# A change to a kernel

A Trainium2 kernel in raw Bass. Each change is traced through the code before it is run; then its result is given, and at the end why.

## The inputs

From the reference program:

~~~python
D_MODEL = 1024
BATCH = 1
SEQ = 256
DEPTH = 2
N_A_LAYERS = DEPTH // 2
N_B_LAYERS = DEPTH - N_A_LAYERS
EPS = 1e-6
N_ADA = 6
MLSTM_HEADS = 4
MLSTM_QK_DIM = D_MODEL // (2 * MLSTM_HEADS)
MLSTM_V_DIM = D_MODEL // MLSTM_HEADS
MLSTM_CHUNK = 64
GATE_SOFTCAP = 15.0
MLSTM_QK_W = MLSTM_HEADS * MLSTM_QK_DIM
MLSTM_V_W = MLSTM_HEADS * MLSTM_V_DIM
MLSTM_PROJ = 2 * MLSTM_QK_W + MLSTM_V_W + D_MODEL + 2 * MLSTM_HEADS
FOX_HEADS = 8
FOX_HEAD_DIM = D_MODEL // FOX_HEADS
Q_BLOCK = 128
PEER_HEADS = 8
PEER_KEYS = 128
PEER_EXPERTS = PEER_KEYS * PEER_KEYS
PEER_QUERY_DIM = 256
PEER_HALF = PEER_QUERY_DIM // 2
PEER_TOPK = 16
PEER_TOKEN_CHUNK = 128
kernel_name = "yoco_mlstm_fox_peer_adaln"
F32 = jnp.float32
_drawn_inputs = setup_inputs
def setup_inputs(seed: int = 0) -> dict:
    key = jax.random.key(seed)
    ks = jax.random.split(key, 26)
    D = D_MODEL
    s = D ** -0.5
    def nrm(k, shape, scale):
        return jax.random.normal(k, shape, F32) * scale
    def gain(k, shape):
        return 1.0 + 0.02 * jax.random.normal(k, shape, F32)
    return {
        "x": nrm(ks[0], (BATCH, SEQ, D), 1.0),
        "c": nrm(ks[1], (BATCH, D), 1.0),
        "ada_w": nrm(ks[2], (DEPTH, D, N_ADA * D), s),
        "ada_b": nrm(ks[3], (DEPTH, N_ADA * D), 0.02),
        "mix_norm": gain(ks[4], (DEPTH, D)),
        "ffn_norm": gain(ks[5], (DEPTH, D)),
        "a_w_in": nrm(ks[6], (N_A_LAYERS, D, MLSTM_PROJ), s),
        "a_b_i": nrm(ks[7], (N_A_LAYERS, MLSTM_HEADS), 0.1),
        "a_b_f": 3.0 + 3.0 * jax.random.uniform(ks[8], (N_A_LAYERS, MLSTM_HEADS), F32),
        "a_h_norm": gain(ks[9], (N_A_LAYERS, D)),
        "a_w_out": nrm(ks[10], (N_A_LAYERS, D, D), s),
        "kv_ada_w": nrm(ks[11], (D, 2 * D), s),
        "kv_ada_b": nrm(ks[12], (2 * D,), 0.02),
        "kv_norm": gain(ks[13], (D,)),
        "kv_w": nrm(ks[14], (D, 2 * D + FOX_HEADS), s),
        "kv_b_f": 2.0 + 0.5 * jax.random.normal(ks[15], (FOX_HEADS,), F32),
        "kv_k_norm": gain(ks[16], (FOX_HEAD_DIM,)),
        "b_w_qo": nrm(ks[17], (N_B_LAYERS, D, 2 * D), s),
        "b_q_norm": gain(ks[18], (N_B_LAYERS, FOX_HEAD_DIM)),
        "b_w_out": nrm(ks[19], (N_B_LAYERS, D, D), s),
        "peer_wq": nrm(ks[20], (DEPTH, D, PEER_HEADS * PEER_QUERY_DIM), s),
        "peer_subkeys": nrm(ks[21], (DEPTH, 2, PEER_KEYS, PEER_HALF), PEER_HALF ** -0.5),
        "peer_u": nrm(ks[22], (DEPTH, PEER_EXPERTS, D), s),
        "peer_v": nrm(ks[23], (DEPTH, PEER_EXPERTS, D), PEER_HEADS ** -0.5),
    }
def setup_inputs(seed=0):
    import zlib
    import numpy as np
    out = dict(_drawn_inputs(seed))
    spreads = {}
    factors = {'a_b_i': 8.0,
     'a_h_norm': 3.208,
     'kv_ada_b': 4.393,
     'kv_norm': 6.573,
     'kv_k_norm': 7.718,
     'b_q_norm': 8.0}
    for name, (base, spread) in spreads.items():
        noise = np.random.default_rng([zlib.crc32(name.encode()), seed]).standard_normal(out[name].shape)
        drawn = base * np.exp(spread * noise) if base else spread * noise
        out[name] = __import__('jax').numpy.asarray(drawn.astype(out[name].dtype))
    for name, factor in factors.items():
        out[name] = (out[name] * factor).astype(out[name].dtype)
    return out
~~~

## The kernel

This version passes the check below. Parts that the changes do not touch are left out, as marked.

~~~python
from contextlib import ExitStack
import concourse.bass as bass
from concourse import mybir
F32 = mybir.dt.float32
F32R = mybir.dt.float32r
U32 = mybir.dt.uint32
ALU = mybir.AluOpType
ACT = mybir.ActivationFunctionType
AX = mybir.AxisListType
P = 128
D = 1024
DC = D // P
T = 256
G = T // P
# ... lines 15 to 17 left out
N_ADA = 6
ML_H = 4
ML_DK = D // (2 * ML_H)
ML_DV = D // ML_H
CAP = 15.0
FX_H = 8
FX_D = D // FX_H
PR_H = 8
# ... lines 26 to 29 left out
SEL = PR_H * PR_K
WCOLS = 512
MODS = 2 * N_ADA * DC + 2 * DC
def mod_col(layer, what):
    return (layer * N_ADA + what) * DC
SH1, SC1, G1, SH2, SC2, G2 = range(N_ADA)
# ... lines 36 to 45 left out
class Chip:
    def __init__(self, nc, ctx):
        self.nc = nc
        sb = lambda name, shape, dt=F32: ctx.enter_context(nc.sbuf_tensor(name, shape, dt))
        self.x = sb("x_res", [P, G, D])
# ... lines 51 to 57 left out
        self.pair = [ctx.enter_context(nc.psum_tensor(f"pair{k}", [P, 1024], F32)) for k in range(4)]
# ... lines 59 to 80 left out
class Project:
    def __init__(self, ph, slots, blocks, order):
# ... lines 83 to 89 left out
        self.turn, self.before, users = {}, {}, {}
        for name, (_, _, _, slot) in blocks.items():
            self.turn[name] = len(users.setdefault(slot, []))
# ... lines 93 to 101 left out
        eng.dma_start(self.slots[slot], w.rearrange(rows, p=P)[:, :, col:col + WCOLS]
                      ).then_inc(self.loaded[slot], 16)
    def wait_loaded(self, eng, name):
        slot = self.blocks[name][3]
        eng.wait_ge(self.loaded[slot], 16 * (self.turn[name] + 1))
        return self.slots[slot]
    def rows(self, eng, name, out, xT, first, end):
        w = self.wait_loaded(eng, name)
        for c in range(first, end):
            mm = eng.matmul(out[:, :], xT[:, c * P:(c + 1) * P], w[:, c, :], start=(c == 0), stop=(c == DC - 1))
        if end == DC:
# ... lines 113 to 131 left out
class AdaSum:
    def __init__(self, ph, chip, mats, slots, slot_of):
        self.chip, self.mats, self.slots, self.slot_of = chip, mats, slots, slot_of
        self.loaded = [ph.sem(f"ada_loaded{n}") for n in range(len(slots))]
        self.added = ph.sem("ada_added")
        self.turn = [slot_of[:n].count(slot) for n, slot in enumerate(slot_of)]
        self.before = [max([m for m in range(n) if slot_of[m] == slot], default=None) for n, slot in enumerate(slot_of)]
    def load(self, eng, first, count):
        for n in range(first, first + count):
            m, k = divmod(n, DC)
            w, col, _ = self.mats[m]
            if self.before[n] is not None:
                eng.wait_ge(self.added, self.before[n] + 1)
            eng.dma_start(self.slots[self.slot_of[n]], w.rearrange("(p k) n -> p k n", k=DC)[:, k, col:col + D]
                          ).then_inc(self.loaded[self.slot_of[n]], 16)
    def add(self, eng, first, count):
        for n in range(first, first + count):
            m, k = divmod(n, DC)
            acc, factor, src = self.mats[m][2], self.chip.cs[:, k:k + 1], self.slots[self.slot_of[n]]
            eng.wait_ge(self.loaded[self.slot_of[n]], 16 * (self.turn[n] + 1))
            if k == 0:
                eng.tensor_scalar(acc, src, factor, None, ALU.mult).then_inc(self.added, 1)
            else:
                eng.wait_ge(self.added, n)
                eng.scalar_tensor_tensor(out=acc, in0=src, scalar=factor, in1=acc, op0=ALU.mult, op1=ALU.add
                                         ).then_inc(self.added, 1)
class Behind:
# ... lines 159 to 161 left out
    def upto(self, at):
        while self.at is not None and self.at <= at:
            tile = next(self.pieces, "end")
            self.at = None if tile == "end" else at + 1 if tile is None else tile + self.shift
# ... lines 166 to 168 left out
        self.diag_done, self.spread, self.done = (ph.sem(n) for n in ("gate_diag_done", "gate_spread", "gate_row_done"))
    def dve(self, eng, gate):
        for c in range(DC):
            eng.tensor_scalar(self.diag[:, c * P:(c + 1) * P], self.chip.ident[:, :],
                              self.chip.mod[:, gate + c:gate + c + 1], None, ALU.mult).then_inc(self.diag_done, 1)
    def pe(self, eng, i):
        eng.wait_ge(self.diag_done, DC * (i + 1))
        for half in range(2):
            mm = eng.matmul(self.banks[half][:, :], self.chip.ones[:, :], self.diag[:, half * 512:(half + 1) * 512],
                            start=True, stop=True)
        mm.then_inc(self.spread, 1)
    def act(self, eng, i, row, pair):
        eng.wait_ge(self.spread, i + 1)
        eng.activation(row[:, :], pair[:, :], ACT.Copy).then_inc(self.done, 1)
# ... lines 183 to 191 stand in the diff
    GROUPS = LAYERS * G
    N = GROUPS * SEL
    PAIRS = PR_H // 2
    PER = 2 * PR_K
    BLOCKS = GROUPS * PAIRS
    EDGES = list(range(0, PER, 2 * BATCH)) + list(range(PER, N + 1, BATCH))
    NEAR_AT = 48
    ACT_SHIFT, DVE_SHIFT, POOL_SHIFT = 8, 14, 14 + U_SLOTS
    u_rows = a["peer_u"].rearrange("l e d -> (l e) d")
    v_rows = a["peer_v"].rearrange("l e d -> (l e) d")
    wi, wk, wq = a["a_w_in"][0], a["kv_w"], a["b_w_qo"][0]
    qk_cols, v_cols = ML_H * ML_DK, ML_H * ML_DV
    GATES = 2 * qk_cols + v_cols + D
    with ExitStack() as ctx:
        ph = Phase(nc, ctx, "net")
        bank, pair, x = chip.bank, chip.pair, chip.x
        acc = (pair[0], pair[1])
        work = ph.sb("work", [P, 6 * D])
# ... lines 210 to 216 stand in the diff
        spare = ph.sb("spare", [P, 4 * T])
        x_tok = ph.sb("x_tok", [P, D])
        cols = ph.sb("cols", [P, 4 * N])
        row_ffn, row_mix = ph.sb("row_ffn", [P, D]), ph.sb("row_mix", [P, D])
        diags = ph.sb("diags", [P, DIAGS * P])
        diag = [diags[:, k * P:(k + 1) * P] for k in range(DIAGS)]
        flat = kT[:, :, :].rearrange("p h t -> p (h t)")
        weight_slots = [part.rearrange("p (c n) -> p c n", c=DC) for part in (
            u_all[:, 0:4 * D], v_all[:, 0:4 * D], v_all[:, 4 * D:8 * D], ph.sb("w0", [P, 4 * D])[:, :],
            ph.sb("w1", [P, 4 * D])[:, :])]
        o_cols = 2 * qk_cols + v_cols
        wo = a["a_w_out"][0]
        blocks = {"k": (wi, qk_cols, FEATURES, 0), "q": (wi, 0, FEATURES, 1),
                  "v0": (wi, 2 * qk_cols, GROUP, 2), "v1": (wi, 2 * qk_cols + WCOLS, GROUP, 3),
# ... lines 231 to 237 left out
        for n in range(8):
            blocks[f"vec{n}"] = (a["ada_w"][1], G1 * D + n * WCOLS, VECTOR, 4 - n % 2)
# ... lines 240 to 242 left out
        for g in range(G):
# ... lines 244 to 249 left out
        order += [(f"vec{n}", 0) for n in range(8)] + [(f"{name}/{g}", 0) for g in range(G) for name in CHAIN]
        pj = Project(ph, weight_slots, blocks, order)
        VECTORS = 8
        so = [v_all[:, (8 + g) * D:(9 + g) * D] for g in range(G)]
        ada_slots = [src[:, n * D:(n + 1) * D] for src in (u_all, v_all) for n in range(8)] + so + [x_tok[:, :]]
# ... lines 255 to 258 left out
        ada = AdaSum(ph, chip, [(a["ada_w"][0], 0, sc0[:, 0:D]), (a["ada_w"][0], D, sc0[:, D:2 * D]),
                                (a["ada_w"][0], 2 * D, cols[:, 0:D]), (a["ada_w"][0], 3 * D, cols[:, D:2 * D]),
                                (a["ada_w"][0], 4 * D, sc0[:, 0:D]), (a["ada_w"][0], 5 * D, sc0[:, D:2 * D]),
                                (a["ada_w"][1], D, row_ffn[:, :]), (a["ada_w"][1], 0, B[:, :]),
                                (a["kv_ada_w"], 0, flat[:, 0:D]), (a["kv_ada_w"], D, flat[:, D:2 * D])],
                     ada_slots, [n if n < 16 else (4, 5, 6, 7, 16, 17)[(n - 16) % 6] for n in range(48)] + ada_late)
        ADA = 80
        mq = flat[:, 0:D].rearrange("p (h t) -> p h t", h=ML_H)
        mk = flat[:, D:2 * D].rearrange("p (h t) -> p h t", h=ML_H)
# ... lines 268 to 273 left out
        gate_bias = diags[0:1, 0:D]
        xT = work[:, 2 * D:4 * D].rearrange("p (g c t) -> p g c t", g=G, c=DC)
        dot, act, w = (cols[:, n * N:(n + 1) * N] for n in range(3))
        idx = cols[:, 3 * N:4 * N].rearrange("p (i k) -> p i k", i=BLOCKS).bitcast(U32)
# ... lines 278 to 286 left out
        acol, ecol = ph.sb("acol", [P, G, ML_H]), ph.sb("ecol", [P, G, ML_H])
        ssq, den, rr = (ph.sb(n, [P, G, ML_H]) for n in ("ssq_ml", "den", "rr"))
# ... lines 289 to 315 left out
        x_in = [ph.sem(f"x_in{g}") for g in range(G)]
# ... lines 317 to 319 left out
        ada_ps, mod_ready, xT_done, bias_ready = (ph.sem(n) for n in ("ada_ps", "mod_ready", "xT_done", "bias_ready"))
# ... lines 321 to 323 left out
        ml_evac, ml_rows, ml_scores, arg_done, pw_done, sd_done, row_ps, num_ps, num_sq, hmean, hroot, y_ready = (
# ... lines 325 to 333 left out
        v_in = [ph.sem(f"v_in{k}") for k in range(V_SLOTS)]
        copied, tok_turned, dot_done, gelu_done, w_done, diag_done, summed = (
            ph.sem(n) for n in ("x_copied", "tok_turned", "dot_done", "gelu_done", "w_done", "weight_diag_done",
                                "summed"))
        row_done, vec_ps = ph.sem("row_done"), ph.sem("vec_ps")
        x_ffn, x_mix = ph.sem("x_ffn"), ph.sem("x_mix")
        ss_done, mean_done, root_done, xs_done, x_turned = (
            ph.sem(n) for n in ("ss_done", "mean_done", "root_done", "xs_done", "x_turned"))
        xkv_done, xq_done, xn_done = ph.sem("xkv_done"), ph.sem("xq_done"), ph.sem("xn_done")
        f_ps, f_abs, f_read, F_done, fcol_ps, fcol_done = (
            ph.sem(n) for n in ("f_ps", "f_abs", "f_read", "F_done", "fcol_ps", "fcol_done"))
        hsq_done, hmean_done, hroot_done, hn_done, h_turned, hT_done = (
            ph.sem(n) for n in ("hsq_done", "hmean_done", "hroot_done", "hn_done", "h_turned", "hT_done"))
        v_done, so_done = ph.sem("v_done"), ph.sem("so_done")
        score_ps, lg_done, max_done, pr_done, pT_ps, pT_done, att_ps, y_done = (
            ph.sem(n) for n in ("score_ps", "lg_done", "max_done", "pr_done", "pT_ps", "pT_done", "att_ps", "y_done"))
        y_turned, yT_done = ph.sem("y_turned"), ph.sem("yT_done")
        tok_near, half_copied = ph.sem("tok_near"), ph.sem("x_half_copied")
        stored = ph.sem("stored")
        block = ctx.enter_context(nc.Block())
        NORM = {(0, 0, 1): 0, (0, 1, 1): 1, (0, 0, 2): 2, (0, 1, 2): 3,
# ... lines 355 to 361 stand in the diff
            return tiles * 7 // 5
        START = [SEL * (g + 1) for g in range(G)]
        BATCHES = [2, 4]
        WIDTH = [P, 2 * P]
        before = [0, BATCHES[0]]
        END = [39, 46]
        WQ_EVERY = 5
        AUX = bank[7]
        def query_bank(r):
            return bank[3] if r == 1 else bank[6 + r % 2]
        def batch_heads(g, b):
            n = FX_H // BATCHES[g]
            return range(b * n, (b + 1) * n)
        def batch_banks(b):
# ... lines 376 to 378 left out
        @block.sync
        def _(eng):
            eng.dma_start(chip.cs[:, :], a["c"].rearrange("o (p k) -> (o p) k", k=DC)).then_inc(c_in, 16)
            eng.dma_start(wg[:, :, :], wi.rearrange("(c p) n -> p c n", p=P)[:, :, GATES:GATES + 2 * ML_H]
                          ).then_inc(wg_in, 16)
            eng.dma_start(bi[:, :], a["a_b_i"].rearrange("o h -> h o")).then_inc(bias_in, 16)
            eng.dma_start(bfg[:, :], a["a_b_f"].rearrange("o h -> h o")).then_inc(bias_in, 16)
            eng.dma_start(bf[:, :], a["kv_b_f"].rearrange("(h o) -> h o", o=1)).then_inc(f_in, 16)
            eng.wait_ge(ada.added, 10)
            pj.load(eng, "k")
            eng.wait_ge(ada.added, 12)
            pj.load(eng, "q")
            eng.wait_ge(ada.added, 16)
            for name in ("v0", "v1", "o0", "o1", "out0", "out1", "wq0"):
# ... lines 393 to 399 stand in the diff
                for name in CHAIN:
                    pj.load(eng, f"{name}/{g}")
            for g in range(G):
                eng.wait_ge(x_ffn, G + g + 1)
                eng.dma_start(out[g * P:(g + 1) * P, :], x[:, g, :]).then_inc(stored, 16)
            eng.wait_ge(stored, 16 * G)
        @block.gpsimd
        def _(eng):
            ada.load(eng, 0, 2)
            eng.memset(chip.ident[:, :], 0.0).then_inc(pool_step, 1)
            eng.memset(chip.minus_half[:, :], -0.5).then_inc(const_done, 1)
            eng.memset(chip.ones[:, :], 1.0).then_inc(const_done, 1)
            eng.memset(tri[:, :], 0.0).then_inc(pool_step, 1)
            eng.memset(mask[:, :], 0.0).then_inc(pool_step, 1)
# ... lines 414 to 416 left out
            ada.load(eng, 2, 14)
# ... lines 418 to 423 left out
            def norm_root(i):
                eng.wait_ge(mean_done, i + 1)
                rsqrt(eng, chip, ss[:, i:i + 1], [P, 1]).then_inc(root_done, 1)
            def mlstm_root(g):
                eng.wait_ge(hmean, g + 1)
                rsqrt(eng, chip, rr[:, g, :], [P, ML_H]).then_inc(hroot, 1)
            eng.wait_ge(const_done, 1)
            norm_root(0)
            norm_root(1)
            ada.load(eng, 16, TOK_FIRST - 16)
            eng.wait_ge(sk_ps, 1)
            ada.load(eng, TOK_FIRST, 56 - TOK_FIRST)
            mlstm_root(0)
            ada.load(eng, 56, 11)
# ... lines 438 to 446 stand in the diff
                    yield s + slower(4)
                    norm_root(NORM[1, g, 1])
                    yield s + slower(14)
                    eng.wait_ge(hmean_done, 2 * g + 1)
                    rsqrt(eng, chip, hss[:, :], [P, FX_H]).then_inc(hroot_done, 1)
                    yield s + slower(18)
                    eng.wait_ge(hmean_done, 2 * g + 2)
                    rsqrt(eng, chip, hss[:, :], [P, FX_H]).then_inc(hroot_done, 1)
                    yield s + slower(END[g]) + slower(9)
                    norm_root(NORM[1, g, 2])
            def gather(rows, n, slot, landed):
                i, k = divmod(n, PER)
                eng.indirect_dma_start(slot, None, rows,
                                       bass.IndirectOffsetOnAxis(ap=idx[:, i, k:k + 1], axis=0)).then_inc(landed, 16)
            behind = Behind(roots(), POOL_SHIFT)
            eng.wait_ge(pj.done, pj.through("o1", 1))
            m = 0
            for n in range(N + LAG):
                if n < N:
                    if n == 0:
                        eng.wait_ge(idx_first, 1)
                    elif n == PR_K or n % PER == 0:
                        eng.wait_ge(idx_done, n // PER + 1)
                    if n >= U_SLOTS:
                        eng.wait_ge(dot_done, n - U_SLOTS + 1)
                    if n == 4:
                        eng.wait_ge(ada.added, ADA)
                    behind.upto(n)
# ... lines 475 to 482 stand in the diff
                    m += 1
        @block.tensor
        def _(eng):
            def turn(dst, src):
                for c in range(DC):
                    mm = eng.transpose(dst[:, c * P:(c + 1) * P], src[:, c * P:(c + 1) * P], chip.ident[:, :])
                return mm
            def column_sums(src, first, count, to):
                for j in range(count):
                    mm = eng.matmul(to[:, j:j + 1], src[:, (first + j) * P:(first + j + 1) * P], chip.ones[:, 0:1],
                                    start=True, stop=True)
                mm.then_inc(ada_ps, 1)
            eng.wait_ge(ident_done, 1)
            eng.wait_ge(const_done, 2)
            eng.wait_ge(rows_in, 16 * 8)
            eng.transpose(AUX[:, 128:128 + MODS], vecb, chip.ident[0:MODS, 0:MODS])
            eng.transpose(AUX[:, 256:256 + GAINS], vecg, chip.ident[0:GAINS, 0:GAINS]).then_inc(vec_turned, 1)
# ... lines 500 to 503 left out
            for g in range(G):
                eng.wait_ge(xs_done, g + 1)
                turn(pair[g], (A, B)[g]).then_inc(x_turned, 1)
            eng.wait_ge(ada.added, DC)
            eng.wait_ge(vec_read, 2)
            column_sums(sc0, 0, DC, AUX[:, 0:DC])
            eng.wait_ge(ada.added, 2 * DC)
            column_sums(sc0, DC, DC, AUX[:, DC:2 * DC])
            eng.wait_ge(xT_done, G)
# ... lines 513 to 527 left out
            for n, src in enumerate((ai, em)):
                for g in range(G):
                    at = 96 + (n * G + g) * ML_H
                    mm = eng.transpose(AUX[:, at:at + ML_H], src[:, g * P:(g + 1) * P], chip.ident[0:ML_H, 0:ML_H])
# ... lines 532 to 545 left out
            def sums(g, dst):
# ... lines 547 to 552 left out
                if g == 1:
                    eng.wait_ge(mod_ready, 2)
                    eng.wait_ge(ada.added, 8 * DC)
                    column_sums(B, 0, DC, AUX[:, 4 * DC:5 * DC])
                for h in range(ML_H):
                    at = 112 + g * ML_H + h
                    for kg in range(g + 1):
                        mm = eng.matmul(AUX[:, at:at + 1], weights[kg][:, h * P:(h + 1) * P], chip.ones[:, 0:1],
# ... lines 561 to 569 left out
            eng.wait_ge(ada.added, 4 * DC)
# ... lines 571 to 577 left out
            eng.wait_ge(y_ready, 1)
            turn(pair[2], A).then_inc(ml_turned, 1)
# ... lines 580 to 586 left out
            column_sums(cols, DC, DC, AUX[:, 2 * DC:3 * DC])
            eng.wait_ge(ada.added, 5 * DC)
            column_sums(sc0, 0, DC, AUX[:, 3 * DC:4 * DC])
            eng.wait_ge(sd_done, 3)
            pj.part(eng, "v1", 1, bank[0], Dw, 0)
            eng.wait_ge(xs_done, 3)
            turn(pair[2], A).then_inc(x_turned, 1)
# ... lines 594 to 613 left out
            def turn_tokens(layer, g):
                turn(pair[2], xn_of(layer, g)).then_inc(tok_turned, 1)
            def turn_half(half):
                for c in range(half * DC // 2, (half + 1) * DC // 2):
                    at = c % (DC // 2) * P
                    mm = eng.transpose(AUX[:, at:at + P], F[:, c * P:(c + 1) * P], chip.ident[:, :])
# ... lines 620 to 630 left out
            eng.wait_ge(ml_evac, 8)
            sums(1, pair[0])
            pj.whole(eng, "o0b", 1, bank[3], Dw)
            eng.wait_ge(so_done0, 4)
            query(1, "wq1", C, 0)
            eng.wait_ge(y_ready, 2)
            turn(pair[0], B).then_inc(ml_turned, 1)
            query(1, "wq1", C, 1)
            eng.wait_ge(copied, 1)
            turn_query(1)
            score_keys(1)
            eng.wait_ge(ml_yT, 2)
            pj.whole(eng, "out0b", 1, bank[2], F)
            pj.whole(eng, "out1", 1, bank[3], F)
# ... lines 645 to 653 stand in the diff
                    if r == 2:
                        eng.wait_ge(xn_done, 4)
                    query(r, f"wq{j}", xn_of(0, g), 0)
                    yield None
                    query(r, f"wq{j}", xn_of(0, g), 1)
                    yield None
                    yield None
                    if r == 3:
                        eng.wait_ge(mod_ready, 3)
                    turn_query(r)
                    yield None
                    yield None
                    score_keys(r)
                yield QUERY_AT[7] + 8
                eng.wait_ge(q_copied, 8)
                turn_half(0)
                yield QUERY_AT[7] + 12
                eng.wait_ge(half_copied, 1)
                turn_half(1)
            def vectors():
# ... lines 674 to 677 left out
                eng.wait_ge(ada.added, ADA)
# ... lines 679 to 699 left out
            def chain(g):
# ... lines 701 to 709 left out
                eng.wait_ge(xs_done, NORM[1, g, 1] + 1)
                if g == 0:
                    eng.wait_ge(rows.done, 2)
                    eng.wait_ge(copied, G)
                else:
                    eng.wait_ge(sc_done, 12)
                turn(pair[2], A).then_inc(x_turned, 1)
# ... lines 717 to 719 left out
                for c in range(DC):
                    mm = eng.matmul(bank[6][0:FX_H, 0:P], wf[:, c, :], B[:, c * P:(c + 1) * P],
# ... lines 722 to 724 left out
                yield from project("K0", bank[4], B)
                yield s + slower(10)
                yield from project("K1", bank[5], B)
# ... lines 728 to 738 left out
                turn(pair[2], Dw).then_inc(h_turned, 1)
                yield s + slower(18)
                eng.wait_ge(hT_done, 2 * g + 1)
                yield from project("V0", bank[4], B)
                yield s + slower(20)
                yield from project("V1", bank[5], B)
                yield s + slower(21)
                eng.wait_ge(hn_done, 2 * g + 2)
                turn(pair[3], Dw).then_inc(h_turned, 1)
# ... lines 748 to 759 left out
                def turn_weights(b):
# ... lines 761 to 763 left out
                    for i in range(4):
                        mm = eng.transpose(batch_banks(b)[0][:, i * P:(i + 1) * P],
                                           B[:, half + i * P:half + (i + 1) * P], chip.ident[:, :])
# ... lines 767 to 811 left out
                turn(pair[2], Dw).then_inc(y_turned, 1)
                yield e + slower(2)
                eng.wait_ge(yT_done, g + 1)
                yield from project("OUT0", bank[6], B)
                yield e + slower(4)
                yield from project("OUT1", bank[7], B)
                yield e + slower(11)
                eng.wait_ge(xs_done, NORM[1, g, 2] + 1)
                turn(pair[2], A).then_inc(x_turned, 1)
# ... lines 821 to 823 left out
                for j in range(5):
                    r, at = 8 + 4 * g + j, e + slower(13) + WQ_EVERY * j
                    yield at
                    if j >= 1:
                        if j == 1:
                            eng.wait_ge(copied, G + g + 1)
# ... lines 830 to 847 left out
            for n in range(N):
                q, k = divmod(n, SEL)
                eng.wait_ge(v_in[n % V_SLOTS], 16 * (n // V_SLOTS + 1))
# ... lines 851 to 853 left out
                for half in range(2):
                    at = slice(half * 512, (half + 1) * 512)
                    mm = eng.matmul(acc[q % 2][:, at], diag[n % DIAGS][:, :], vb[n % V_SLOTS][:, at],
# ... lines 857 to 860 left out
        def _(eng):
# ... lines 862 to 869 left out
            for g in range(G):
                eng.dma_start(x[:, g, :], a["x"][g * P:(g + 1) * P, :]).then_inc(x_in[g], 16)
            for dst, src, at, n in vectors_in:
                eng.dma_start(dst[at:at + n, :], src).then_inc(rows_in, 16)
            eng.dma_start(sk, a["peer_subkeys"].rearrange("l h k d -> k (l h) d")).then_inc(sk_in, 16)
            eng.dma_start(gate_bias, a["ada_b"][0:1, G1 * D:(G1 + 1) * D]).then_inc(gate_in, 16)
            eng.wait_ge(c_in, 16)
            eng.activation(sig[:, :], chip.cs[:, :], ACT.Sigmoid).then_inc(sig_done, 1)
            def square(i, g):
                eng.activation((A, B)[g if i < 4 else 0], x[:, g, :], ACT.Square, accum_out=ss[:, i:i + 1]
                               ).then_inc(ss_done, 1)
            def scale(i, g):
                eng.wait_ge(root_done, i + 1)
                eng.activation((A, B)[g if i < 4 else 0], x[:, g, :], ACT.Copy, scale=ss[:, i:i + 1]).then_inc(xs_done, 1)
            def evacuate(dst, src, coef, shift, first, count):
                for c in range(first, first + count):
# ... lines 886 to 891 stand in the diff
            for g in range(G):
                eng.wait_ge(x_in[g], 16)
                square(g, g)
            for g in range(G):
                scale(g, g)
            eng.wait_ge(sk_ps, 1)
            eng.activation(skT[:, :, :], bank[6][:, 0:4 * P], ACT.Copy).then_inc(sk_done, 1)
            eng.wait_ge(mod_ready, 1)
            eng.wait_ge(x_turned, 2)
            evacuate(Dw, pair[1], coef_mix[0], mod_col(0, SH1), 0, DC).then_inc(xT_done, 1)
            eng.wait_ge(bias_ready, 2)
            eng.wait_ge(gates_ps, 1)
            eng.activation(ti, bank[6][0:ML_H, 0:T], ACT.Tanh, bias=bi[:, 0:1], scale=1.0 / CAP).then_inc(tanh_done, 1)
            eng.activation(tf, bank[6][0:ML_H, T:2 * T], ACT.Tanh, bias=bfg[:, 0:1], scale=1.0 / CAP
# ... lines 906 to 930 left out
            eng.wait_ge(ada.added, 6 * DC)
            eng.activation(so[0][:, 0:WCOLS], bank[1][:, :], ACT.Sigmoid).then_inc(so_done0, 1)
            def head_squares(g, src):
# ... lines 934 to 937 left out
                done.then_inc(num_sq, 1)
# ... lines 939 to 960 left out
            eng.wait_ge(x_mix, 1)
            square(2, 0)
            scale(2, 0)
            eng.wait_ge(x_turned, 3)
            eng.wait_ge(mod_ready, 2)
            evacuate(C, pair[2], coef_ffn[0], mod_col(0, SH2), DC // 2, DC // 2).then_inc(xn_done, 1)
# ... lines 967 to 982 left out
            def copy_tokens(layer, g):
                eng.wait_ge(tok_turned, layer * (G + 1) + g + 1)
                if layer:
                    eng.wait_ge(dot_done, SEL * (g + 1) + NEAR_AT)
                    eng.wait_ge(tok_near, g + 2)
                else:
                    eng.wait_ge(ada.added, TOK_LAST + 1)
                eng.activation(x_tok[:, :], pair[2][:, :], ACT.Copy).then_inc(copied, 1)
            def copy_half(half, copied):
                eng.wait_ge(tok_turned, 2 + half)
                eng.wait_ge(dot_done, NEAR_AT)
                eng.wait_ge(tok_near, 1)
                eng.activation(x_tok[:, half * 512:(half + 1) * 512], AUX[:, :], ACT.Copy).then_inc(copied, 1)
            copy_query(0, "wq0", 0)
            copy_turned(0)
            copy_scores(0, sc[0], 0)
            take_values("v1", 1, WCOLS, bank[0])
            copy_tokens(0, 0)
            eng.wait_ge(pj.done, pj.through("o1", 1))
            eng.wait_ge(ada.added, ADA)
            eng.activation(so[1][:, WCOLS:2 * WCOLS], bank[2][:, :], ACT.Sigmoid).then_inc(so_done0, 1)
            head_squares(1, pair[0])
            eng.wait_ge(pj.done, pj.through("o0b", 1))
# ... lines 1006 to 1023 stand in the diff
                eng.wait_ge(xn_done, 4)
                near_tokens(0)
                for r in range(2, 8):
                    g, j = FIRST[r]
                    yield QUERY_AT[r] + 2
                    copy_query(r, f"wq{j}", g)
                    yield QUERY_AT[r] + 4
                    copy_turned(r)
                    yield QUERY_AT[r] + 6
                    copy_scores(r, sc[g], j)
                yield QUERY_AT[7] + 10
                copy_half(0, half_copied)
                yield QUERY_AT[7] + 13
                copy_half(1, copied)
            def vectors():
                yield ROW_AT + 6
                eng.wait_ge(ada_ps, 9)
# ... lines 1041 to 1050 left out
            def chain(g):
                s, e = START[g], START[g] + slower(END[g])
                width = WIDTH[g]
                first, second = NORM[1, g, 1], NORM[1, g, 2]
                yield s + slower(2)
                eng.wait_ge(x_ffn, g + 1)
                square(first, g)
                near_tokens(g + 1)
                yield s + slower(5)
                scale(first, g)
                yield s + slower(7)
                eng.wait_ge(x_turned, first + 1)
                for half in (1, 0):
                    if half == 0:
                        eng.wait_ge(xkv_done, 2 * g + 1)
                    evacuate(C, pair[2], coef_mix[1], mod_col(1, SH1), half * DC // 2, DC // 2).then_inc(xq_done, 1)
# ... lines 1067 to 1093 left out
                def soft(b):
# ... lines 1095 to 1098 left out
                    for i, h in enumerate(batch_heads(g, b)):
                        at = slice(half + i * width, half + (i + 1) * width)
                        done = eng.activation(B[:, at], A[:, at], ACT.Exp, bias=nmax[:, h:h + 1],
# ... lines 1102 to 1130 left out
                eng.activation(B, pair[2][:, :], ACT.Copy).then_inc(yT_done, 1)
                yield e + slower(7)
                eng.wait_ge(x_mix, G + g + 1)
                square(second, g)
# ... lines 1135 to 1137 left out
                eng.wait_ge(x_turned, second + 1)
                evacuate(C, pair[2], coef_ffn[1], mod_col(1, SH2), DC // 2, DC // 2).then_inc(xn_done, 1)
# ... lines 1140 to 1149 left out
                    if j >= 1:
                        yield at + 3
                        eng.wait_ge(idx_done, 4 + 8 * g)
                        copy_scores(r - 1, sc[0], j - 1)
                if g == 1:
                    yield e + slower(14) + 5 * WQ_EVERY
                    rows.act(eng, 2, row_ffn, pair[2])
            def everything():
                yield from first_queries()
                yield from vectors()
                yield from chain(0)
                yield from chain(1)
                yield START[1] + SEL + 2
                eng.wait_ge(x_ffn, G + 1)
# ... lines 1164 to 1171 stand in the diff
                for n in range(first, end):
                    if n >= DIAGS:
                        eng.wait_ge(summed, n - DIAGS + 1)
                    eng.activation(diag[n % DIAGS][:, :], chip.ident[:, :], ACT.Copy, scale=w[:, n:n + 1]
                                   ).then_inc(diag_done, 1)
                    behind.upto(n)
        @block.vector
        def _(eng):
            n_step = Count()
            def step(instruction):
                instruction.then_inc(dve_step, 1)
                return n_step.up()
            def top16(rows):
                upper = [step(eng.max(out[..., 0:8], values)) for values, out, _, _ in rows]
# ... lines 1186 to 1203 left out
            def route(i):
                q, b = divmod(i, PAIRS)
                scores = sc[1 if q == 1 else 0]
                eng.wait_ge(sc_done, RANK[q // G, q % G, b] + 1)
# ... lines 1208 to 1249 left out
                eng.tensor_scalar(idx[:, i, :], key[:, 0, :], float(q // G * PR_EXPERTS), None, ALU.add
# ... lines 1251 to 1293 left out
                        op0=ALU.mult, op1=ALU.add)))
                    eng.tensor_scalar(idx[:, 0, cut], key[:, 0, cut], 0.0, None, ALU.add
                                      ).then_inc((idx_first, idx_done)[h], 1)
            def normalise(i):
                eng.wait_ge(exp_done, i + 1)
                eng.wait_ge(dve_step, step(eng.tensor_reduce(gsum[:, :], gate[:, i, :, :], AX.X, ALU.add)))
                eng.wait_ge(dve_step, step(eng.reciprocal(gsum[:, :], gsum[:, :])))
                eng.wait_ge(dve_step, step(eng.tensor_tensor(
                    gate[:, i, :, :], gate[:, i, :, :], gsum[:, :].unsqueeze(2).to_broadcast([P, 2, PR_K]), ALU.mult)))
            def weigh(b):
                first, end = EDGES[b], EDGES[b + 1]
                cols = slice(first, end)
                i, k = divmod(first, PER)
                eng.wait_ge(gelu_done, b + 1)
                eng.tensor_tensor(w[:, cols], act[:, cols],
                                  gate[:, i, :, :].rearrange("p h k -> p (h k)")[:, k:k + end - first], ALU.mult
                                  ).then_inc(w_done, 1)
# ... lines 1311 to 1317 stand in the diff
                for i in range(2, BLOCKS):
                    if i in READY:
                        yield READY[i]
                    yield from route(i)
            def mean(i):
                eng.wait_ge(ss_done, i + 1)
                eng.tensor_scalar(ss[:, i:i + 1], ss[:, i:i + 1], 1.0 / D, EPS, ALU.mult, ALU.add).then_inc(mean_done, 1)
            def evacuate(dst, src, coef, shift, first, count):
                for c in range(first, first + count):
                    done = eng.tensor_scalar(dst[:, c * P:(c + 1) * P], src[:, c * P:(c + 1) * P], coef[:, c:c + 1],
                                             chip.mod[:, shift + c:shift + c + 1], ALU.mult, ALU.add)
                return done
            def coefficients(dst, scale, gain):
                return eng.scalar_tensor_tensor(out=dst[:, :], in0=chip.mod[:, scale:scale + DC], scalar=1.0,
                                                in1=chip.gains[:, gain:gain + DC], op0=ALU.add, op1=ALU.mult)
            def add_mod(at, src, count):
                return step(eng.tensor_tensor(chip.mod[:, at:at + count], chip.mod[:, at:at + count], src, ALU.add))
            def add_mix(g, y):
                tmp = (A, B)[g]
                eng.wait_ge(dve_step, step(eng.tensor_tensor(tmp, y[:, :], row_mix[:, :], ALU.mult)))
                eng.tensor_tensor(x[:, g, :], x[:, g, :], tmp, ALU.add).then_inc(x_mix, 1)
            def add_ffn(q):
                g = q % G
# ... lines 1341 to 1343 left out
                eng.wait_ge(rows.done, 2 if q < G else 3)
                eng.wait_ge(dve_step, step(eng.tensor_tensor(A, acc[g][:, :], row_ffn[:, :], ALU.mult)))
                eng.tensor_tensor(x[:, g, :], x[:, g, :], A, ALU.add).then_inc(x_ffn, 1)
            def mlstm_scale(g):
                eng.wait_ge(num_sq, g + 1)
                d, e, r = den[:, g, :], ecol[:, g, :], rr[:, g, :]
                eng.wait_ge(dve_step, step(eng.tensor_copy(r, AUX[:, 112 + g * ML_H:112 + (g + 1) * ML_H])))
                eng.wait_ge(dve_step, step(eng.scalar_tensor_tensor(out=d, in0=r, scalar=-1.0, in1=r, op0=ALU.mult,
                                                                    op1=ALU.max)))
                eng.wait_ge(dve_step, step(eng.tensor_tensor(d, d, e, ALU.max)))
                eng.wait_ge(dve_step, step(eng.reciprocal(d, d)))
                eng.wait_ge(dve_step, step(eng.tensor_tensor(r, ssq[:, g, :], d, ALU.mult)))
                eng.wait_ge(dve_step, step(eng.tensor_tensor(r, r, d, ALU.mult)))
                eng.tensor_scalar(r, r, 1.0 / ML_DV, EPS, ALU.mult, ALU.add).then_inc(hmean, 1)
            def mlstm_y(g, src):
                dst = (A, B)[g]
# ... lines 1360 to 1366 left out
                done.then_inc(y_ready, 1)
# ... lines 1368 to 1370 left out
            ada.add(eng, 0, 5)
            mean(0)
            mean(1)
            ada.add(eng, 5, 5)
            eng.wait_ge(vec_turned, 1)
            eng.tensor_copy(chip.mod[:, :], AUX[:, 128:128 + MODS]).then_inc(vec_read, 1)
            eng.tensor_copy(chip.gains[:, :], AUX[:, 256:256 + GAINS]).then_inc(vec_read, 1)
            ada.add(eng, 10, 6)
# ... lines 1379 to 1382 left out
            eng.wait_ge(ada_ps, 2)
            eng.wait_ge(dve_step, add_mod(mod_col(0, SH1), AUX[:, 0:2 * DC], 2 * DC))
            coefficients(coef_mix[0], mod_col(0, SC1), MIX_NORM).then_inc(mod_ready, 1)
            eng.wait_ge(mod_ready, 1)
            eng.wait_ge(x_turned, 1)
            evacuate(C, pair[0], coef_mix[0], mod_col(0, SH1), 0, DC).then_inc(xT_done, 1)
            ada.add(eng, 16, 6)
# ... lines 1390 to 1397 left out
            ada.add(eng, 22, 18)
            eng.wait_ge(cols_ps, 1)
            eng.tensor_copy(acol[:, :, :], AUX[:, 96:96 + G * ML_H]).then_inc(cols_done, 1)
            eng.tensor_copy(ecol[:, :, :], AUX[:, 96 + G * ML_H:96 + 2 * G * ML_H]).then_inc(cols_done, 1)
            ada.add(eng, 40, 4)
# ... lines 1403 to 1415 left out
            ada.add(eng, 44, 6)
            mlstm_scale(0)
            ada.add(eng, 50, 4)
            mlstm_y(0, pair[2])
            ada.add(eng, 54, 3)
            eng.wait_ge(pw_done, 2)
            masked(2, pw[2], bank[0])
            weighed(1, 2, bank[1])
            weighed(2, 3, bank[6])
            ada.add(eng, 57, 5)
            eng.wait_ge(pj.done, pj.through("out1", 0))
            eng.wait_ge(row_copied, 1)
            add_mix(0, pair[1])
            ada.add(eng, 62, 1)
            mean(2)
            eng.wait_ge(ada_ps, 4)
            eng.wait_ge(dve_step, add_mod(mod_col(0, SH2), AUX[:, 2 * DC:4 * DC], 2 * DC))
            coefficients(coef_ffn[0], mod_col(0, SC2), FFN_NORM).then_inc(mod_ready, 1)
            ada.add(eng, 63, 3)
            eng.wait_ge(mod_ready, 2)
            eng.wait_ge(x_turned, 3)
# ... lines 1437 to 1458 stand in the diff
                                  ).then_inc(mod_ready, 1)
                yield ROW_AT - 4
                eng.wait_ge(x_turned, 4)
                rows.dve(eng, mod_col(0, G2))
                yield VEC_END + 1
                eng.wait_ge(vec_ps, VECTORS)
                add_mod(mod_col(1, G1), bank[6][:, 0:4 * DC], 4 * DC)
                add_mod(mod_col(1, SC1), bank[6][:, 4 * DC:5 * DC], DC)
                eng.wait_ge(dve_step, add_mod(KV_SH, bank[6][:, 5 * DC:7 * DC], 2 * DC))
                for coef, at, gain in ((coef_mix[1], mod_col(1, SC1), MIX_NORM + DC), (coef_kv, KV_SC, KV_NORM), (coef_ffn[1], mod_col(1, SC2), FFN_NORM + DC)):
                    last = step(coefficients(coef, at, gain))
                eng.wait_ge(dve_step, last)
                eng.wait_ge(rows.spread, 1)
                rows.dve(eng, mod_col(1, G1))
            def chain(g):
                s, e = START[g], START[g] + slower(END[g])
                heads, width = FX_H // BATCHES[g], WIDTH[g]
                first, second = NORM[1, g, 1], NORM[1, g, 2]
# ... lines 1477 to 1479 left out
                mean(first)
                yield s + slower(7)
                eng.wait_ge(x_turned, first + 1)
                for half in (0, 1):
                    if half == 1:
                        eng.wait_ge(xq_done, 2 * g + 1)
                    evacuate(B, pair[2], coef_kv, KV_SH, half * DC // 2, DC // 2).then_inc(xkv_done, 1)
# ... lines 1487 to 1580 left out
                eng.tensor_tensor(x[:, g, :], x[:, g, :], A, ALU.add).then_inc(x_mix, 1)
# ... lines 1582 to 1584 left out
                eng.wait_ge(x_turned, second + 1)
                evacuate(C, pair[2], coef_ffn[1], mod_col(1, SH2), 0, DC // 2).then_inc(xn_done, 1)
                if g == 1:
                    yield e + slower(12) + 5 * WQ_EVERY
                    rows.dve(eng, mod_col(1, G2))
# ... lines 1590 to 1595 left out
            ahead = Behind(routes(), DVE_SHIFT)
            behind = Behind(everything(), DVE_SHIFT)
            for n in range(N):
# ... lines 1599 to 1606 left out
                eng.scalar_tensor_tensor(out=u, in0=u, scalar=1.0, in1=tokens[:, :], op0=ALU.mult,
                                         op1=ALU.mult, accum_out=dot[:, n:n + 1]).then_inc(dot_done, 1)
                if n == 2 * BATCH:
                    normalise(0)
                if n - 2 in EDGES[1:-1]:
                    weigh(EDGES.index(n - 2) - 1)
# ... lines 1613 to 1616 left out
            weigh(len(EDGES) - 2)
# ... lines 1618 to 1624 left out
def kernel(**inputs):
# ... lines 1626 to 1630 left out
    for name in _INS:
        v = np.ascontiguousarray(inputs[name])
        if name == "x":
            v = v.reshape(T, D)
        arrays[f"in_{name}"] = v
        args[name] = nc.dram_tensor(f"in_{name}", v.shape, mybir.dt.from_np(v.dtype), kind="ExternalInput").ap()
    out = nc.dram_tensor("out_x", (T, D), F32, kind="ExternalOutput").ap()
    program(nc, args, out)
    r = run_bass_kernel_spmd(nc, [arrays], core_ids=[0])
    return r.results[0]["out_x"].reshape(1, T, D)
~~~

## The check

Each version is built for the chip and then run in the instruction-level simulator with its race detector on. The run must end, and the outputs must be finite and agree with the reference within bounds. A version can fail by a data race, a semaphore race, a deadlock, NaN or inf, wrong values, a read of memory that it has not written, or a refusal by the build. The simulator fills memory that was never written with NaN and refuses most reads of bytes that still belong to an earlier tile.

## Change 1, to the kernel above

~~~diff
--- before.py
+++ after.py
@@ -183,9 +183,9 @@
 def network(nc, chip, a, out):
     U_SLOTS = 8
     V_SLOTS = 10
-    LAG, FIRST_LAG = 12, 17
+    LAG, FIRST_LAG = 12, 20
     def lag(m):
-        return max(LAG, FIRST_LAG - m // 2) - max(0, m - (N - 48)) // 8
+        return (10 if m < G else max(LAG, FIRST_LAG - m // 2)) - max(0, m - (N - 48)) // 8
     BATCH = 4
     DIAGS = 16
     LAYERS = 2
@@ -210,7 +210,7 @@
         A, B, C, Dw, E, F = (work[:, n * D:(n + 1) * D] for n in range(6))
         u_all, v_all = ph.sb("u", [P, U_SLOTS * D]), ph.sb("v", [P, V_SLOTS * D])
         ub = [u_all[:, n * D:(n + 1) * D] for n in range(U_SLOTS)]
-        vb = [v_all[:, n * D:(n + 1) * D] for n in range(V_SLOTS)]
+        vb = [v_all[:, n * D:(n + 1) * D] for n in (8, 9, 0, 1, 2, 3, 4, 5, 6, 7)]
         kT = ph.sb("kT", [P, FX_H, T])
         v = ph.sb("values", [P, G, D])
         sc0 = ph.sb("sc", [P, 2 * D])
@@ -355,7 +355,7 @@
                 (1, 0, 1): 4, (1, 0, 2): 5, (1, 1, 1): 6, (1, 1, 2): 7}
         RANK = {(0, g, j): r for r, (g, j) in enumerate(FIRST)}
         RANK.update({(1, g, j): 8 + 4 * g + j for g in range(G) for j in range(4)})
-        QUERY_AT = {2: 3, 3: 6, 4: 9, 5: 15, 6: 21, 7: 26}
+        QUERY_AT = {2: 6, 3: 9, 4: 12, 5: 17, 6: 22, 7: 27}
         ROW_AT, VEC_AT, VEC_EVERY = 46, 52, 8
         VEC_END = VEC_AT + VEC_EVERY * (VECTORS - 1) + 3
         def slower(tiles):
@@ -393,7 +393,7 @@
                 pj.load(eng, name)
             eng.dma_start(wf[:, :, :], wk.rearrange("(c p) n -> p c n", p=P)[:, :, 2 * D:2 * D + FX_H]
                           ).then_inc(f_in, 16)
-            eng.wait_ge(ada.added, 68)
+            eng.wait_ge(ada.added, 62)
             for name in ["o0b", "wq1", "out0b"] + wide:
                 pj.load(eng, name)
             for g in range(G):
@@ -438,9 +438,9 @@
             norm_root(2)
             ada.load(eng, 67, 13)
             def roots():
-                yield 3 - POOL_SHIFT
+                yield 7 - POOL_SHIFT
                 mlstm_root(1)
-                yield 20 - POOL_SHIFT
+                yield 27 - POOL_SHIFT
                 norm_root(3)
                 for g in range(G):
                     s = START[g]
@@ -475,8 +475,9 @@
                     gather(u_rows, n, ub[n % U_SLOTS], u_in[n % U_SLOTS])
                 while m < N and m + lag(m) <= n:
                     if m == 0:
+                        eng.wait_ge(y_ready, G)
+                    if m == G:
                         eng.wait_ge(pj.done, pj.through("out1", 1))
-                        eng.wait_ge(y_ready, G)
                     if m >= V_SLOTS:
                         eng.wait_ge(summed, m - V_SLOTS + 1)
                     gather(v_rows, m, vb[m % V_SLOTS], v_in[m % V_SLOTS])
@@ -645,9 +646,10 @@
             eng.wait_ge(sc_done, 2)
             eng.wait_ge(ada.added, 6 * DC)
             column_sums(sc0, DC, DC, bank[5][:, 0:DC])
-            eng.wait_ge(xs_done, 4)
-            turn(pair[1], B).then_inc(x_turned, 1)
             def first_queries():
+                yield 4
+                eng.wait_ge(xs_done, 4)
+                turn(pair[1], B).then_inc(x_turned, 1)
                 for r in range(2, 8):
                     g, j = FIRST[r]
                     yield QUERY_AT[r]
@@ -886,6 +888,10 @@
                     done = eng.activation(dst[:, c * P:(c + 1) * P], src[:, c * P:(c + 1) * P], ACT.Identity,
                                           scale=coef[:, c:c + 1], bias=chip.mod[:, shift + c:shift + c + 1])
                 return done
+            def activate(b):
+                first, end = EDGES[b], EDGES[b + 1]
+                eng.wait_ge(dot_done, end)
+                eng.activation(act[:, first:end], dot[:, first:end], ACT.Gelu).then_inc(gelu_done, 1)
             def exponent(i):
                 eng.wait_ge(diff_done, i + 1)
                 eng.activation(gate[:, i, :, :], gate[:, i, :, :], ACT.Exp).then_inc(exp_done, 1)
@@ -1006,18 +1012,19 @@
             eng.activation(so[1][:, 0:WCOLS], bank[3][:, :], ACT.Sigmoid).then_inc(so_done0, 1)
             exponent(0)
             take_y(1, pair[0], F)
+            activate(0)
             copy_query(1, "wq1", 0)
             copy_turned(1)
             copy_scores(1, sc[0], 1)
-            eng.wait_ge(x_mix, 2)
-            square(3, 1)
             def near_tokens(q):
                 eng.wait_ge(copied, q + 1)
                 eng.activation(acc[(q + 1) % 2][:, :], x_tok[:, :], ACT.Copy).then_inc(tok_near, 1)
             def first_queries():
-                yield 2 - ACT_SHIFT
+                yield 15 - ACT_SHIFT
+                eng.wait_ge(x_mix, 2)
+                square(3, 1)
                 scale(3, 1)
-                yield 4 - ACT_SHIFT
+                yield 17 - ACT_SHIFT
                 eng.wait_ge(x_turned, 4)
                 evacuate(F, pair[1], coef_ffn[0], mod_col(0, SH2), DC // 2, DC // 2).then_inc(xn_done, 1)
                 yield QUERY_AT[2] + 1
@@ -1164,8 +1171,8 @@
                 near_tokens(3)
             behind = Behind(everything(), ACT_SHIFT)
             for b, (first, end) in enumerate(zip(EDGES, EDGES[1:])):
-                eng.wait_ge(dot_done, end)
-                eng.activation(act[:, first:end], dot[:, first:end], ACT.Gelu).then_inc(gelu_done, 1)
+                if b:
+                    activate(b)
                 if first % PER == PER // 2 and first // PER + 1 < BLOCKS:
                     exponent(first // PER + 1)
                 eng.wait_ge(w_done, b + 1)
@@ -1311,7 +1318,7 @@
             READY = {8: START[0] + slower(END[0]) + slower(20), 12: START[1] + slower(END[1]) + slower(20)}
             READY.update({i: QUERY_AT[RANK[0, i // PAIRS, i % PAIRS]] + 7 for i in range(2, 2 * PAIRS)})
             def routes():
-                yield 4 - DVE_SHIFT
+                yield 12 - DVE_SHIFT
                 for n, _ in enumerate(route(1)):
                     if n % 2:
                         yield
@@ -1437,22 +1444,23 @@
             evacuate(C, pair[2], coef_ffn[0], mod_col(0, SH2), 0, DC // 2).then_inc(xn_done, 1)
             ada.add(eng, 66, 14)
             route_first()
-            eng.wait_ge(ada_ps, 5)
-            eng.wait_ge(num_sq, 2)
-            add_mod(mod_col(1, SH1), AUX[:, 4 * DC:5 * DC], DC)
-            mlstm_scale(1)
             def vectors():
                 yield 1 - DVE_SHIFT
+                eng.wait_ge(ada_ps, 5)
+                eng.wait_ge(num_sq, 2)
+                add_mod(mod_col(1, SH1), AUX[:, 4 * DC:5 * DC], DC)
+                mlstm_scale(1)
+                yield 4 - DVE_SHIFT
                 mlstm_y(1, pair[0])
-                yield 9 - DVE_SHIFT
+                yield 19 - DVE_SHIFT
                 eng.wait_ge(pj.done, pj.through("out1", 1))
                 add_mix(1, pair[1])
-                yield 11 - DVE_SHIFT
+                yield 21 - DVE_SHIFT
                 mean(3)
-                yield 15 - DVE_SHIFT
+                yield 27 - DVE_SHIFT
                 eng.wait_ge(x_turned, 4)
                 evacuate(F, pair[1], coef_ffn[0], mod_col(0, SH2), 0, DC // 2).then_inc(xn_done, 1)
-                yield 16 - DVE_SHIFT
+                yield 28 - DVE_SHIFT
                 eng.wait_ge(ada_ps, 6)
                 at = mod_col(0, G2)
                 eng.tensor_tensor(chip.mod[:, at:at + DC], chip.mod[:, at:at + DC], bank[5][:, 0:DC], ALU.add
~~~

### Trace

**Step 1. Hunks in order.**
- `lag`: `FIRST_LAG` 17 to 20, and 10 for m < 2. This moves the V gathers on Pool.
- `vb`: slots 0 and 1 become v_all columns 8D:10D (the bytes of `so`), the rest 0:8D.
- `QUERY_AT`: r=2..7 move from 3,6,9,15,21,26 to 6,9,12,17,22,27.
- Sync: `ada.added` wait 68 becomes 62 before o0b, wq1, out0b and `wide`.
- Pool `roots`: mlstm_root(1) at n=7, norm_root(3) at n=27.
- Pool V gathers: m=0 waits y_ready, m=2 waits out1/1.
- PE: the turn of B into pair[1] moves to tile 4.
- ACT: `activate(b)` helper, with `activate(0)` before copy_query(1). square/scale(3) at n=15, evacuation of F at n=17.
- DVE: route(1) starts at n=12 instead of 4. mlstm_scale(1) at 1, mlstm_y at 4, add_mix at 19, mean at 21, evacuation at 27, mod at 28.

**Step 2. The permuted V slots.** Does a gather overwrite live bytes? m=0 fires at n=10 and m=1 at n=11, into `so[0]` and `so[1]`. The last readers are the `mlstm_y` calls, and `eng.wait_ge(y_ready, G)` covers both. These columns are also ada slots 16 and 17. The n==4 line `eng.wait_ge(ada.added, ADA)` precedes n=10 on the same queue. m=2 has lag max(12, 19)=19, so n=21. It goes to v_all column 0, part of weight slot 1, after `pj.through("out1", 1)`. `v_in[n % V_SLOTS]` and the PE's `vb[n % V_SLOTS]` use the same index. Nothing is overwritten early.

**Step 3. Sync wait 62.** `pj.load` has its own slot ordering. Whether an ada item 62..67 shares a weight slot depends on `ada_late`, which is left out. Waiting for less adds no cycle.

**Step 4. Early ACT activate(0).** It waits dot_done 8. Can DVE reach dot 7? n=1 needs ada_ps 5 and num_sq 2. `head_squares(1, pair[0])` comes earlier on ACT, and sums(1) is in the PE prologue. n=4 mlstm_y needs hroot 2. Pool gives that at n=7, where it needs only hmean 2 from DVE n=1. Gathers 0..7 wait on no dots. `take_y` needs y_ready 2, which DVE n=4 gives. So activate(0) completes. DVE n=8 normalise(0) needs exponent(0), already issued, and n=10 weigh(0) gets gelu_done 1.

**Step 5. The x_mix / root / turn chain.** ACT n=15 is in batch 1 (8..15), after w_done 2 from DVE n=18. It waits x_mix 2 (DVE 19), then square, DVE mean at 21, Pool norm_root(3) at 27. Before 27, Pool needs v gathers through m=12 at n=26, which wait summed 3, so PE tiles 0..2. The PE turn at tile 4 waits xs_done 4, later than those tiles if the PE shift is zero (that line is left out). At n=27 `behind.upto(n)` precedes the V gathers m=13 and 14, so summed 5 is asked only after the root is issued. No cycle here. Bytes: B is rewritten after x_mix 2, which follows out1 and so the PE's turn of B. pair[1] is read by add_mix before the turn. DVE reads bank 2 and ACT bank 3, so these two do not collide.

**Step 6. DVE 27/28.** ACT n=17, in batch 2, needs w_done 3 from DVE n=26. PE tile 6 waits xn_done 4, given by DVE 27 and ACT 17. The bank[5] read at n=28 raises mod_ready 3, which r=3 waits for before turn_query. `near_tokens(0)` writes pair[1] after xn_done 4. These close.

**Step 7. QUERY_AT against the batch edges.** Could DVE wait for scores that ACT can copy only after a later DVE tile? ACT's copy_scores(r) sits at n = QUERY_AT+6+8. The route's READY sits at DVE n = QUERY_AT+7+14. Edges are 0, 8, 16, 24, 32, 36, 40, ... and `if n - 2 in EDGES[1:-1]` places the weigh of a batch ending at e at DVE n=e+2. ACT waits `w_done, b + 1` before any tile of batch b.
- r=2: ACT 20 (batch to 24, weigh at 26), DVE 27.
- r=3: ACT 23 (26), DVE 30.
- r=4: ACT 26 (batch 24..31, weigh(3) at 34), DVE 33.
- r=5: ACT 31 (34), DVE 38.
- r=6: ACT 36 (weigh at 42), DVE 43.
- r=7: ACT 41 (46), DVE 48.

Only r=4 is the wrong way round. Before the change it was ACT 23 (weigh at 26) and DVE 30.

**Step 8. Does r=4 bind?** It binds if r=4 is (0,2), so that route(2) is the next route. `FIRST` is left out. The printed evidence: r=2 waits `xn_done, 4`, the second group's F, so r=2 looks like (1,0). In the old version r=2 had ACT 17 (weigh at 26) against DVE 24, so route(2) could hardly have been r=2. Only w0 and w1 stay out of the gather buffers, which suggests using wq0 and wq1 for both groups before loading wq2: (0,0),(0,1),(1,0),(1,1),(0,2). Then route(2) begins at DVE 33.

**Step 9. Following that case.** DVE at 33 runs `eng.wait_ge(sc_done, RANK[...] + 1)`, value 5, as the first act of route(2). ACT has passed activate(3) (dot_done 32) and stands at `eng.wait_ge(w_done, 4)`. copy_turned(4) at ACT 24 and copy_scores(4) at 26 lie behind it. weigh(3) is DVE n=34, behind the route's wait. The Trainium skill's PSUM page calls ScalarE and VectorE queues strict FIFO, so neither steps past. Could route(1) last beyond 33? It yields every second step from n=12, so it would need over 40 steps. Later routes have about 32 tiles each, so it ends sooner.

**Step 10. Weighing.** Data hazards on the moved V slots, B, F and pair[1] close on printed waits. The sync relaxation is unseen. The strongest fault is the ACT/DVE cycle at w_done 4 and sc_done 5. It holds on every schedule if `FIRST[4]` is (0,2), and vanishes if (0,2) is r=3. The forecast is a deadlock, with real doubt from the omitted list.

Verdict before the run: it deadlocks (chance of passing: 40 in 100).

### Result

The version deadlocked.

~~~text
DeadlockException: Deadlock detected!
simulate(): machine quiescent with 33 timeline(s) still parked — deadlock:
  core 0 I-10388: parked on SemWait { wait: SyncWait { sync_type: semaphore, id: 178, ant_name: Some("net_sc_done"), wait_mode: sem_ge_imm, wait_value: Some(5), wait_reg: None }, receive_overhead_ns: 7 }
  core 0 I-5053: parked on SemWait { wait: SyncWait { sync_type: semaphore, id: 181, ant_name: Some("net_qT_done"), wait_mode: sem_ge_imm, wait_value: Some(5), wait_reg: None }, receive_overhead_ns: 29 }
[cut]
~~~

## Trying a fix

Steps 7 to 9 found this: `net_sc_done` 5 is the fifth-score wait on DVE, and `net_qT_done` 5 is likely PE's for r=4, both behind ACT's `w_done` 4. The message is cut. The repair must put r=4's route after DVE tile 34; `QUERY_AT[4]` of 14 gives 35.

~~~diff
--- before.py
+++ after.py
@@ -356,5 +356,5 @@
         RANK = {(0, g, j): r for r, (g, j) in enumerate(FIRST)}
         RANK.update({(1, g, j): 8 + 4 * g + j for g in range(G) for j in range(4)})
-        QUERY_AT = {2: 6, 3: 9, 4: 12, 5: 17, 6: 22, 7: 27}
+        QUERY_AT = {2: 6, 3: 9, 4: 14, 5: 17, 6: 22, 7: 27}
         ROW_AT, VEC_AT, VEC_EVERY = 46, 52, 8
         VEC_END = VEC_AT + VEC_EVERY * (VECTORS - 1) + 3
~~~

The route now asks at 14 + 7 + 14 = 35, one tile after `weigh(3)`, while ACT copies the scores at 28, inside the batch that this weigh releases. The r=5 to 7 pairs keep their order. The new risk is that the route must finish before the indices for gather 64 are wanted, 29 tiles later; route 12 has only 22. A race hidden behind the deadlock, such as one from the earlier weight loads, remains possible. Chance of passing: 77 in 100.

The patched version passed the check.

The run confirms that the cycle at r=4 is gone; the patched version was not run on a chip. The patch cures the fault. It places r=4's `copy_turned`, `copy_scores` and route two tiles later than the change did. PE's entries for r=4 do not move: by the `yield` lines each query takes five tiles on PE, so r=2, started from 6, and then r=3 hold r=4 back to entry 16 with `4: 12` and with `4: 14` alike. The count of 29 tiles before gather 64 assumes that (0,2) has rank 4, which rests on the left-out `FIRST`. "The repair must put r=4's route after DVE tile 34" is too strong: `4: 9` puts `copy_scores` at ACT 23, in the batch freed at DVE 26, before the route at 30. That place is untested.

## Why change 1 failed

The deciding rule is in the code: a route's wait on `sc_done` must come after the `weigh` on DVE that frees the ACT batch that holds the score copy. In the passing kernel `4: 9` kept r=4's ACT copies in the batch 16..23, which DVE frees before that route. A chip would hang as well: the PSUM page makes the ScalarE and VectorE queues strict FIFO, and the waits are circular.

The trace in hindsight. Step 7 decided it: it set each copy's ACT tile and batch against its route's DVE tile and found only r=4 reversed. Recounting gives the same pairs for r=2 to 7. Steps 7 and 9 hold.

Step 8 rested on the left-out `FIRST`. Its inference from the old r=2 timing (17, freed at 26, against 24) was sound, and the result settles that the rank-4 route blocks, though the printed message names neither its `FIRST` entry nor ACT's wait on `w_done` 4; that wait follows from the tile counts. Step 5 assumed a PE shift of zero and took the banks of pair[1] from a mapping that is not printed. Step 9's estimate of the length of route(1) also lacked its lines. The unseen sync relaxation in step 3 did not keep the patched version from passing.

To carry over. When a change shifts entries of a tile schedule shared by several in-order queues, map each entry to the batch it now falls in, and check that the instruction that frees that batch is issued before the consumer's wait on its own queue.
